# A change to a kernel

A Trainium2 kernel in Tile. Each change is traced through the code before it is run; then its result is given, and at the end why.

## The reference

~~~python
import jax, jax.numpy as jnp
from jax import lax
import numpy as np
D_MODEL = 1024
BATCH = 1
SEQ = 1024
DEPTH = 1
EPS = 1e-6
POOL_WINDOWS = (2, 4, 8, 16)
N_POOL_GROUPS = len(POOL_WINDOWS)
POOL_WIDTH = D_MODEL // 2
POOL_GC = POOL_WIDTH // N_POOL_GROUPS
HEAD_DIM = 64
N_Q_HEADS = (D_MODEL // 2) // HEAD_DIM
N_KV_HEADS = 2
GROUP = N_Q_HEADS // N_KV_HEADS
ATTN_WIDTH = N_Q_HEADS * HEAD_DIM
KV_WIDTH = N_KV_HEADS * HEAD_DIM
WINDOW = 128
BLOCK = 128
NEG_INF = -1e30
ROPE_THETA = 500000.0
ROT_DIM = HEAD_DIM // 4
N_BRANCHES = 2
GATE_WIDTH = N_BRANCHES * D_MODEL
IN_SPLITS = (POOL_WIDTH, POOL_WIDTH + ATTN_WIDTH, POOL_WIDTH + ATTN_WIDTH + KV_WIDTH,
             POOL_WIDTH + ATTN_WIDTH + 2 * KV_WIDTH)
IN_WIDTH = POOL_WIDTH + ATTN_WIDTH + 2 * KV_WIDTH + GATE_WIDTH
D_FF = 4 * D_MODEL
kernel_name = "hybrid_pool_swa_sink_gated_block"
def _rmsnorm(x, g):
    xf = x.astype(jnp.float32)
    r = lax.rsqrt(jnp.mean(xf * xf, axis=-1, keepdims=True) + EPS)
    return (xf * r * g.astype(jnp.float32)).astype(x.dtype)
def _partial_rotary(t, cos, sin):
    half = ROT_DIM // 2
    t1 = t[..., :half]
    t2 = t[..., half:ROT_DIM]
    c = cos[None, :, None, :].astype(t.dtype)
    s = sin[None, :, None, :].astype(t.dtype)
    return jnp.concatenate([t1 * c - t2 * s, t2 * c + t1 * s, t[..., ROT_DIM:]], axis=-1)
def _multiscale_pool(u, w_pool, pool_scale):
    B, S, _ = u.shape
    uf = u.astype(jnp.float32)
    cs = jnp.pad(jnp.cumsum(uf, axis=1), ((0, 0), (1, 0), (0, 0)))
    t = jnp.arange(S)
    pooled = []
    for gi, w in enumerate(POOL_WINDOWS):
        c = cs[..., gi * POOL_GC:(gi + 1) * POOL_GC]
        upper = c[:, 1:]
        lower = jnp.pad(c[:, :S + 1 - w], ((0, 0), (w - 1, 0), (0, 0)))
        count = jnp.minimum(t + 1, w).astype(jnp.float32)[None, :, None]
        pooled.append((upper - lower) / count)
    pooled = jnp.stack(pooled, axis=2)
    diff = (pooled - uf.reshape(B, S, N_POOL_GROUPS, POOL_GC)).astype(u.dtype)
    mixed = jnp.einsum('bsgc,gcd->bsgd', diff, w_pool)
    return mixed.reshape(B, S, POOL_WIDTH) * pool_scale
def _sliding_window_sink_attention(q, k, v, sinks):
    B, S = q.shape[0], q.shape[1]
    nb = S // BLOCK
    qb = q.reshape(B, nb, BLOCK, N_KV_HEADS, GROUP, HEAD_DIM)
    def with_prev(t):
        tb = t.reshape(B, nb, BLOCK, N_KV_HEADS, HEAD_DIM)
        prev = jnp.pad(tb[:, :-1], ((0, 0), (1, 0), (0, 0), (0, 0), (0, 0)))
        return jnp.concatenate([prev, tb], axis=2)
    kk = with_prev(k)
    vv = with_prev(v)
    scale = HEAD_DIM ** -0.5
    s = jnp.einsum('bnqhgd,bnkhd->bnhgqk', qb, kk).astype(jnp.float32) * scale
    qi = jnp.arange(BLOCK)[:, None]
    kj = jnp.arange(2 * BLOCK)[None, :]
    rel = qi + BLOCK - kj
    band = (rel >= 0) & (rel < WINDOW)
    has_prev = (jnp.arange(nb) > 0)[:, None, None] | (kj >= BLOCK)[None]
    valid = band[None] & has_prev
    s = jnp.where(valid[None, :, None, None], s, NEG_INF)
    sink = jnp.broadcast_to(sinks.astype(jnp.float32).reshape(1, 1, N_KV_HEADS, GROUP, 1, 1),
                            s.shape[:-1] + (1,))
    p = jax.nn.softmax(jnp.concatenate([s, sink], axis=-1), axis=-1)[..., :-1]
    o = jnp.einsum('bnhgqk,bnkhd->bnqhgd', p.astype(v.dtype), vv)
    return o.reshape(B, S, ATTN_WIDTH)
def setup_inputs(seed: int = 0) -> dict:
    key = jax.random.key(seed)
    ks = jax.random.split(key, 16)
    nrm = jax.random.normal
    f32 = jnp.float32
    def gain(k):
        return 1.0 + 0.1 * nrm(k, (DEPTH, D_MODEL), f32)
    return {
        "x": nrm(ks[0], (BATCH, SEQ, D_MODEL), f32),
        "g_mix_pre": gain(ks[1]),
        "w_in": nrm(ks[2], (DEPTH, D_MODEL, IN_WIDTH), f32) * D_MODEL ** -0.5,
        "b_in": 0.02 * nrm(ks[3], (DEPTH, IN_WIDTH), f32),
        "w_pool": nrm(ks[4], (DEPTH, N_POOL_GROUPS, POOL_GC, POOL_GC), f32) * POOL_GC ** -0.5,
        "pool_scale": 1.0 + 0.1 * nrm(ks[5], (DEPTH, POOL_WIDTH), f32),
        "attn_sinks": 0.5 * nrm(ks[6], (DEPTH, N_Q_HEADS), f32),
        "w_branch_pool": nrm(ks[7], (DEPTH, POOL_WIDTH, D_MODEL), f32) * POOL_WIDTH ** -0.5,
        "w_branch_attn": nrm(ks[8], (DEPTH, ATTN_WIDTH, D_MODEL), f32) * ATTN_WIDTH ** -0.5,
        "w_out": nrm(ks[9], (DEPTH, D_MODEL, D_MODEL), f32) * D_MODEL ** -0.5,
        "g_mix_post": gain(ks[10]),
        "g_mlp_pre": gain(ks[11]),
        "w_up": nrm(ks[12], (DEPTH, D_MODEL, D_FF), f32) * D_MODEL ** -0.5,
        "w_down": nrm(ks[13], (DEPTH, D_FF, D_MODEL), f32) * D_FF ** -0.5,
        "g_mlp_post": gain(ks[14]),
    }
def reference(x, g_mix_pre, w_in, b_in, w_pool, pool_scale, attn_sinks, w_branch_pool,
              w_branch_attn, w_out, g_mix_post, g_mlp_pre, w_up, w_down, g_mlp_post):
    B, S, _ = x.shape
    pos = jnp.arange(S, dtype=jnp.float32)
    inv_freq = ROPE_THETA ** (-jnp.arange(0, ROT_DIM, 2, dtype=jnp.float32) / ROT_DIM)
    ang = pos[:, None] * inv_freq[None, :]
    cos, sin = jnp.cos(ang), jnp.sin(ang)
    for l in range(DEPTH):
        h = _rmsnorm(x, g_mix_pre[l])
        proj = jnp.einsum('bsd,de->bse', h, w_in[l]) + b_in[l]
        u_pool, q, k, v, gates = jnp.split(proj, IN_SPLITS, axis=-1)
        y_pool = _multiscale_pool(u_pool, w_pool[l], pool_scale[l])
        q = _partial_rotary(q.reshape(B, S, N_Q_HEADS, HEAD_DIM), cos, sin)
        k = _partial_rotary(k.reshape(B, S, N_KV_HEADS, HEAD_DIM), cos, sin)
        v = v.reshape(B, S, N_KV_HEADS, HEAD_DIM)
        y_attn = _sliding_window_sink_attention(
            q.reshape(B, S, N_KV_HEADS, GROUP, HEAD_DIM), k, v, attn_sinks[l])
        g = jax.nn.sigmoid(gates.astype(jnp.float32)).astype(x.dtype)
        g_pool, g_attn = g[..., :D_MODEL], g[..., D_MODEL:]
        merged = (g_pool * jnp.einsum('bsc,cd->bsd', y_pool, w_branch_pool[l])
                  + g_attn * jnp.einsum('bsc,cd->bsd', y_attn, w_branch_attn[l]))
        mix = jnp.einsum('bsd,de->bse', merged, w_out[l])
        x = x + _rmsnorm(mix, g_mix_post[l])
        h2 = _rmsnorm(x, g_mlp_pre[l])
        ff = jnp.einsum('bsf,fd->bsd',
                        jnp.square(jax.nn.relu(jnp.einsum('bsd,df->bsf', h2, w_up[l]))), w_down[l])
        x = x + _rmsnorm(ff, g_mlp_post[l])
    return x
_drawn_inputs = setup_inputs
def setup_inputs(seed=0):
    import zlib
    import numpy as np
    out = dict(_drawn_inputs(seed))
    spreads = {}
    factors = {'b_in': 3.3, 'attn_sinks': 8.0}
    for name, (base, spread) in spreads.items():
        noise = np.random.default_rng([zlib.crc32(name.encode()), seed]).standard_normal(out[name].shape)
        drawn = base * np.exp(spread * noise) if base else spread * noise
        out[name] = __import__('jax').numpy.asarray(drawn.astype(out[name].dtype))
    for name, factor in factors.items():
        out[name] = (out[name] * factor).astype(out[name].dtype)
    return out
~~~

## The kernel

This version passes the check below. Parts that the changes do not touch are left out, as marked.

~~~python
import numpy as np
from contextlib import ExitStack
import concourse.bass as bass
import concourse.tile as tile
from concourse import mybir
from concourse._compat import with_exitstack
F32 = mybir.dt.float32
F32R = mybir.dt.float32r
AF = mybir.ActivationFunctionType
ALU = mybir.AluOpType
AX = mybir.AxisListType
P = 128
S = 1024
D = 1024
NT = S // P
NK = D // P
EPS = 1e-6
NEG = -1e30
WINDOWS = (2, 4, 8, 16)
# ... lines 20 to 30 left out
C_SIN = C_COS + NT * 8
C_CNT = C_SIN + NT * 8
C_N = C_CNT + 16
V_G = 0
V_BU = V_G + 8
V_BG = V_BU + 4
V_PS = V_BG + 16
V_ONE = V_PS + 4
V_N = V_ONE + 1
@with_exitstack
def block_kernel(ctx: ExitStack, tc, xt, x, consts, vecs, sinks, b_qkv, g_post, g_mlp, g_mlp_post,
                 w_qkv, w_u, w_g, w_pool, w_bp, w_ba, w_o, w_up, w_dn, x1_dram, spill, wbp_dram, f_dram, out):
    nc = tc.nc
    act, dve, pool, pe = nc.scalar, nc.vector, nc.gpsimd, nc.tensor
    cp = ctx.enter_context(tc.tile_pool(name="cp", bufs=1))
    bcp = ctx.enter_context(tc.tile_pool(name="bcp", bufs=2))
    st = ctx.enter_context(tc.tile_pool(name="st", bufs=3))
    wp = ctx.enter_context(tc.tile_pool(name="wp", bufs=6))
# ... lines 49 to 55 stand in the diff
        return f"{s}_{cnt[0]}"
    def stage(shape):
        return st.tile([P] + shape, F32, tag="st", name=nm("st"))
# ... lines 59 to 62 left out
    ga_ = ctx.enter_context(tc.tile_pool(name="ga", bufs=6))
# ... lines 64 to 71 left out
    def flat(t):
        return t.rearrange("p a b -> p (a b)")
    def f32(ap):
        return ap.bitcast(F32)
    def split(hi, lo, src, eng=dve, first=None):
        if first is None:
            act.copy(hi, src)
        else:
            first.tensor_copy(hi, src)
        eng.tensor_tensor(lo, src, f32(hi), ALU.subtract)
    def rsqrt(out_r, sums, n):
        s = small()
        act.activation(s[:, :n], sums, AF.Sqrt, scale=1.0 / D, bias=eps)
# ... lines 85 to 97 left out
    def rsqrt_sum(out_r, a, b, n=1):
        s = small()
        ms = small()
        if n == 1:
            act.activation(s[:, :1], a, AF.Sqrt, bias=b)
# ... lines 103 to 116 left out
    cst = cp.tile([P, C_N], F32, name="cst")
    vec = cp.tile([P, V_N], F32, name="vec")
# ... lines 119 to 161 left out
        src = xs[:, th * 512 + a:th * 512 + b]
# ... lines 163 to 170 left out
    for k in range(NK):
# ... lines 172 to 191 left out
        q = wslot([2, 512]) if k < 6 else ga_.tile([P, 2, 512], F32R, tag="ga", name=nm("wq"))
        if k % 2 == 0:
            wkv.append(ga_.tile([P, 2, 2, 256], F32R, tag="ga", name=nm("wkv")))
# ... lines 195 to 211 left out
        if k == 2:
            for i, t in later:
                scaled(xs_[i][1], t, vec[:, V_G + i:V_G + i + 1], 1, 0, 512)
        if k >= 5:
            square_row(k - 5)
    for n in range(3, NT):
        square_row(n)
    nc.sync.dma_start(cst, consts)
# ... lines 220 to 222 left out
    khi = at("khi", 1, [S], F32R)
    klo = at("klo", 1, [S], F32R)
# ... lines 225 to 227 left out
    def tf_of(n):
        if n not in tfs:
            tfs[n] = flat(yy.tile([P, 2, 512], F32, tag="y", name=nm("tf"))) if n in (2, 3, 7) else at("qkv", 3, [1024])
# ... lines 231 to 235 left out
    def rotate(n):
        tf = tf_of(n)
        t = tf[:, :768].rearrange("p (h d) -> p h d", d=HD)
        c = cst[:, C_COS + 8 * n:C_COS + 8 * n + 8].unsqueeze(1).unsqueeze(1).broadcast_to([P, 10, 2, 8])
        s = cst[:, C_SIN + 8 * n:C_SIN + 8 * n + 8].unsqueeze(1).unsqueeze(1).broadcast_to([P, 10, 2, 8])
# ... lines 241 to 246 left out
        eng.tensor_tensor(rot[:, :, 0, :], a[:, :, 0, :], b[:, :, 1, :], ALU.subtract)
        eng.tensor_tensor(rot[:, :, 1, :], a[:, :, 1, :], b[:, :, 0, :], ALU.add)
    vfs = {}
    def split_v(src, tag, bufs):
        t = at(tag, bufs, [6, HD], F32R)
        pool.memset(f32(t[:, ::5, :]), 0.0)
        split(t[:, 1::3, :], t[:, 2:4, :], src, pool, pool)
        return flat(t)
    def post_qkv(n):
        tf = tfs.pop(n)
# ... lines 257 to 262 left out
        split(qt[:, 0, :], qt[:, 1, :], bt)
        ks = slice(n * P, (n + 1) * P)
        split(khi[:, ks], klo[:, ks], bk[:, :P])
# ... lines 266 to 269 left out
        vs[n] = split_v(vf, "v", 4)
        if n:
# ... lines 272 to 277 stand in the diff
        return ap.unsqueeze(1).unsqueeze(1).broadcast_to([P, 2, 2, P])
    def score_all(n):
        for g in range(2):
            score(n, g)
    def score(n, g):
# ... lines 283 to 287 left out
        s4 = scores[n][:, :, 2 * g:2 * g + 2, :]
        sb = bank("sc", [2, 2, 256])
        for i in range(2):
            m = 2 * g + i
            for j, (qx, kx) in enumerate(((0, klo), (1, khi), (0, khi))):
# ... lines 293 to 296 left out
        act.copy(s4, sb[:, :, :, nk - P:nk])
        prev[n, g] = s4, sb[:, :, :, :P] if n else wide(neg)
    prev, soft = {}, {}
    def score_prev(n, g):
        s4, other = prev.pop((n, g))
        dve.copy_predicated(s4, wide(from_prev), other)
# ... lines 303 to 309 left out
    def softmax_exp(n, heads):
# ... lines 311 to 313 left out
        for h in heads:
            act.activation(s8[:, h], s8[:, h], AF.Exp, scale=SCALE, bias=nmx[:, h:h + 1], accum_out=den[:, h:h + 1])
    def softmax_scale(n):
        s8, nmx, es, den = soft.pop(n)
# ... lines 318 to 321 left out
    def attend_t(n):
        s8 = scores.pop(n)
        pt = [at("s4", 4, [NH, P], F32R) for _ in range(2)]
# ... lines 325 to 328 left out
        split(*(flat(t) for t in pt), bs.rearrange("p a b k -> p (a b k)"))
        probs[n] = pt, None
    def attend_own(n):
        if n:
            pt = probs[n][0]
            pc = [at("s4", 4, [NH, P], F32R) for _ in range(2)]
# ... lines 335 to 365 left out
    def load_w(src, shape):
        ws = stage(shape)
        nc.sync.dma_start(ws, src)
        hi, lo = wslot(shape), wslot(shape)
# ... lines 370 to 381 left out
    class Pairs:
# ... lines 383 to 389 left out
        def load(self, f, t=None):
            t = stage([NK, P]) if t is None else t
            nc.sync.dma_start(t, self.src[f])
            self.raw[f] = t
        def operand(self, p, i):
            r0, r1_ = self.raw[2 * p], self.raw.get(2 * p + 1)
            if i in (5, 6, 3):
                if p not in self.sums:
                    self.sums[p] = ga_.tile([P, 2, 4, P], F32, tag="ga", name=nm("ws"))
                    dve.tensor_tensor(self.sums[p][:, 0], r1_[:, :4], r1_[:, 4:], ALU.add)
                src, s2 = self.sums[p][:, 0], self.sums[p][:, 1]
# ... lines 401 to 414 left out
        def both(self, p, i, j, src, tile_):
            hi, lo = tile_([2, 4, P]), tile_([2, 4, P])
# ... lines 417 to 420 left out
            t = self.sums[p] = ga_.tile([P, 2, 4, P], F32, tag="ga", name=nm("ws"))
# ... lines 422 to 450 left out
        def start(self, p, b, src=None):
# ... lines 452 to 512 left out
    def ar(shape):
        return ga_.tile([P] + shape, F32R, tag="ga", name=nm("ar"))
    def half(p, i):
        if i == 1:
            gt.f0[p] = ga_.tile([P, S], F32, tag="ga", name=nm("f0"))
# ... lines 518 to 530 left out
    def load_wb(gi):
        ws = stage([D])
        nc.sync.dma_start(ws, w_bp[gi])
        def parts():
            hi, lo = wb[gi] = wslot([D]), wslot([D])
# ... lines 536 to 539 left out
    def wb_mm(gi):
        whi, wlo = wb[gi]
        t = ga_.tile([P, D], F32, tag="ga", name=nm("wt"))
        bs = [bank("mm") for _ in range(2)]
        for dj, b in enumerate(bs):
            if dj:
                yield 3 * 0.227
            for j, (ph, w) in enumerate(((0, whi), (1, whi), (0, wlo))):
                pe.matmul(b, wpts[0][:, ph, gi, :], w[:, dj * 512:(dj + 1) * 512], start=j == 0, stop=j == 2)
        for dj, b in enumerate(bs):
            act.copy(t[:, dj * 512:(dj + 1) * 512], b)
        nc.sync.dma_start(wbp_dram[:, :, gi, :].rearrange("m c n -> c m n"), t.rearrange("c (m n) -> c m n", n=P))
# ... lines 552 to 554 left out
    def f_spill(p):
        return u_dram[2 * p - 16] if p > 7 else z_dram[2 * p]
    def others():
        for n in range(4, NT):
            bq[n] = bank("mm")
            for k in range(NK):
                mm_q(n, k, bq[n])
                if n == NT - 1 and k == 3:
                    flush(between[0])
                    flush(between[1])
                if k == NK - 1:
                    pre_q(n)
                yield 3 * 0.227
            if n == 5:
                gt.load(2 * spilled[0])
                between[0].append(lambda: gt.operand(spilled[0], 1))
            bkv[n] = bank("mm", [1, 256])
            for k in range(NK):
                mm_kv(n, k)
                if k == NK - 1:
# ... lines 575 to 577 left out
        gt.load(2 * spilled[1])
        steps = [(p, i) for p in spilled + (6, 7) for i in (1, 2)]
        for j, (p, i) in enumerate(steps[:16]):
# ... lines 581 to 584 left out
            if i == 1:
                gt.load(2 * steps[j + 4][0])
            gi = 3 - j // 4
            if j in (0, 4, 9, 13):
                load_wb(gi)
            yield from half(p, i)
            if j % 4 == 3:
                flush(lazy)
                yield from wb_mm(gi)
    stream = others()
    owed = [0.0]
    def fill(t):
        owed[0] += t
        while owed[0] > 0:
            c = next(stream, None)
            if c is None:
                owed[0] = 0.0
# ... lines 602 to 627 stand in the diff
        gate_finish(m, f)
    def gate_finish(m, f):
        dve.tensor_tensor(f, f, rb, ALU.mult)
        if m >= 16:
            chains[m - 16] = f, 0
        else:
            gate_sigmoid(m, f)
    def gate_sigmoid(m, f):
        act.activation(f, f, AF.Sigmoid, bias=vec[:, V_BG + m:V_BG + m + 1])
        nc.scalar.dma_start(z_dram[m], f)
# ... lines 638 to 640 left out
    def gate_result():
        return flat(yy.tile([P, 2, 512], F32, tag="y", name=nm("z")))
    gt = Pairs([w_g[i] for i in range(16)] + [w_u[i] for i in range(4)], ar, gate_result, gate_first, gate_close,
# ... lines 644 to 650 left out
    def scale_gate(kt):
        a = raw_x[kt][0]
        act.activation(a, a, AF.Identity, scale=vec[:, V_G + kt:V_G + kt + 1])
    def sum_gate(kt):
        gb = vec[:, V_G + 4 + kt:V_G + 5 + kt]
        a0, a1, b0, b1 = (t[:, th * 512:(th + 1) * 512] for t in raw_x[kt] for th in range(2))
        dve.tensor_tensor(a0, a1, a0, ALU.subtract)
        dve.scalar_tensor_tensor(a1, b1, gb, a1, ALU.mult, ALU.subtract)
        dve.scalar_tensor_tensor(b1, b1, gb, a0, ALU.mult, ALU.subtract)
        dve.scalar_tensor_tensor(b0, b0, gb, b1, ALU.mult, ALU.subtract)
    def split_gate(kt, place):
        for names, src in zip((("T1", "T3"), ("T4", "T2")), raw_x.pop(kt)):
            hi, lo = place(), place()
            split(flat(hi), flat(lo), src)
            for i, n in enumerate(names):
                gt.X[n][kt] = hi[:, i, :], lo[:, i, :]
    for kt in range(4):
        for n, (k, th) in (("B11", (kt, 0)), ("B21", (4 + kt, 0)), ("B22", (4 + kt, 1))):
            gt.X[n][kt] = xs_[k][th]
    LOW, HIGH = range(4), range(4, 8)
    with tc.manual_schedule(engines={mybir.EngineType.PE, mybir.EngineType.DVE, mybir.EngineType.Activation}):
        rsqrt(r1, ssq[:, :NT], NT)
        make_rb()
        act.activation(warm, r1[:, :1], AF.Exp)
        for n in range(4):
# ... lines 676 to 681 stand in the diff
        pre_q(2)
        rotate(2)
        pre_q(3)
        rotate(3)
        post_qkv(0)
        fill(3.2)
        score_all(0)
# ... lines 689 to 694 stand in the diff
        softmax_exp(0, range(3))
        fill(2.5)
        score_all(1)
        softmax_exp(0, range(3, 8))
        score_prev(1, 0)
        score_prev(1, 1)
        fill(0.7)
        softmax_scale(0)
        post_qkv(2)
        softmax_max(1)
        wps = stage([4, P])
        nc.sync.dma_start(wps, w_pool)
        wpt = yy.tile([P, 2, 4, P], F32R, tag="y", name="wpt")
        split(wpt[:, 0], wpt[:, 1], wps)
        wpts.append(wpt)
        fill(3.7)
        for n in range(NT):
            attend_t(n)
            attend_own(n)
            flush(due[0])
            if n + 1 < NT:
                early = 1.0 if n > 2 else 0.0
                softmax_exp(n + 1, range(4))
                fill(early)
                softmax_exp(n + 1, range(4, 8))
                softmax_scale(n + 1)
                flush(lazy)
                fill((5.0 if n == 1 else 4.4) - early)
                hurry[0] = True
                fill(1.4)
                hurry[0] = False
# ... lines 726 to 733 left out
            flush(due[1])
            hurry[0] = n < NT - 3
            fill(1.2 if n < NT - 1 else 0.0)
            hurry[0] = False
            if n + 2 < NT:
                score_all(n + 2)
                score_prev(n + 2, 0)
                score_prev(n + 2, 1)
            flush(due[1])
            fill({5: 2.0, 6: 2.6, 7: 0.0}.get(n, 0.6))
            if n + 3 < NT:
                post_qkv(n + 3)
# ... lines 746 to 753 stand in the diff
                softmax_max(n + 2)
            if n:
                attend_sum(n - 1)
        gt.sums56(8)
        gt.sums37(8)
# ... lines 759 to 766 stand in the diff
    psum["pool"] = ctx.enter_context(tc.tile_pool(name="ps", bufs=4, space=bass.MemoryType.PSUM,
                                                reuse_waits="tile"))
    psum["bufs"] = {"at": 4, "mm": 4}
    gp_pool = tc.tile_pool(name="gp", bufs=17, reuse_waits="tile")
    gp = gp_pool.__enter__()
    def g32(shape):
        return gp.tile([P] + shape, F32, tag="g", name=nm("g"))
    def gr(shape):
        return gp.tile([P] + shape, F32R, tag="g", name=nm("gr"))
    def g_place():
        return g32([S])
    def load_f0(p):
        f = gt.f0[p] = ga_.tile([P, S], F32, tag="ga", name=nm("f0")) if 1 <= p <= 7 else g32([S])
        nc.sync.dma_start(f, f_spill(p))
        if p not in (6, 7):
            nc.gpsimd.dma_start(f[:, :512], f_spill(p)[:, 512:], accum_op=ALU.add)
    def xp_tile(shape):
        return xp.tile([P] + shape, F32R, tag="x", name=nm("wx"))
    def load_pair_of(p):
        gt.load(2 * p)
        gt.load(2 * p + 1, xp.tile([P, NK, P], F32, tag="x", name=nm("r1")) if p < 6 and p % 2 == 0 else g32([NK, P]))
    with tc.manual_schedule(engines={mybir.EngineType.PE, mybir.EngineType.DVE, mybir.EngineType.Activation,
                                     mybir.EngineType.SP}):
        load_x(1, lambda: flat(yy.tile([P, 2, 512], F32, tag="y", name=nm("xr"))))
        load_x(2, g_place)
        gt.m1(6, bank("mm"), ga_.tile([P, S], F32, tag="ga", name=nm("f0")))
        gt.split37(8, wslot)
        gt.split56(8, wslot)
        gt.m1(7, bank("mm"), ga_.tile([P, S], F32, tag="ga", name=nm("f0")))
        gt.sums56(9)
        gt.sums37(9)
        for p in (6, 7):
            gt.m2(p)
            nc.sync.dma_start(f_spill(p), gt.f0.pop(p))
# ... lines 801 to 806 left out
        held = g32([2, 512])
# ... lines 808 to 814 left out
        load_x(3, lambda: flat(yy.tile([P, 2, 512], F32, tag="y", name=nm("xr"))))
# ... lines 816 to 837 left out
    def early_sums(p):
        f1 = f1s[p] = gate_result()
# ... lines 840 to 848 left out
    def early_third(p):
        f0 = gt.f0[p]
        dve.tensor_tensor(f0[:, 512:], f0[:, 512:], held[:, p - 8, :], ALU.add)
        gate_close(2 * p, gt.f0.pop(p))
    attn_raw, attn = {}, {}
    def attn_load(th, kh):
        t = attn_raw[th, kh] = xp.tile([P, 2, 512], F32, tag="x", name=nm("ya"))
        nc.sync.dma_start(t, y_dram[2 * kh:2 * kh + 2, :, th * 512:(th + 1) * 512].rearrange("m p q -> p m q"))
    def attn_hi(name, o, tile_):
        attn[name] = hi, _ = tile_([2, 512]), tile_([2, 512])
        act.copy(flat(hi), flat(attn_raw[o]))
    def attn_lo(name, o):
        hi, lo = attn[name]
        dve.tensor_tensor(flat(lo), flat(attn_raw[o]), flat(f32(hi)), ALU.subtract)
    def attn_block(name, o, tile_):
        attn_hi(name, o, tile_)
# ... lines 865 to 875 stand in the diff
    V, U = slice(512, 1024), slice(0, 512)
    with tc.manual_schedule(engines=MANUAL):
# ... lines 878 to 882 left out
        gt.mm(gt.chain[0], 0, 6, after=True)
# ... lines 884 to 889 left out
        gt.mm(gt.chain[0], 0, 7, after=True)
        gt.split37(1, wslot)
        for p in range(1, 7):
            load_f0(p + 1)
            load_pair_of(p + 1)
# ... lines 895 to 900 stand in the diff
            dve.tensor_tensor(f1[:, V], f1[:, V], e, ALU.add)
            if p == 1:
                gate_finish(17, f1s.pop(8))
            gt.mm(c, p, 6, after=True)
# ... lines 905 to 912 stand in the diff
            gt.mm(b, p - 1, 4, after=True)
            act.copy(f1[:, U], b)
# ... lines 915 to 926 left out
            if p == 1:
                gate_finish(19, f1s.pop(9))
# ... lines 929 to 934 left out
    def gate_load(m):
        t = g32([S])
        nc.sync.dma_start(t, z_dram[m])
        return t
    za, ba_raw, ba_sums, ba_w, ba_z = [], {}, {}, {}, {}
    ba_first, ba_chain, ba_fifth, ba_f = {}, {}, {}, {}
# ... lines 941 to 960 stand in the diff
    def ba_split(p):
        for a, b, items in ((0, 4, (1, 2)), (4, 6, (4,))):
            t = wslot([2, b - a, P])
            split(flat(t[:, 0]), flat(t[:, 1]), flat(ba_raw[p][:, a:b]))
            ba_put(p, items, t[:, 0], t[:, 1])
    def ba_sums_hi(p):
        hi = wslot([NK, P])
        act.copy(flat(hi), flat(ba_sums[p]))
        ba_sums[p] = ba_sums[p], hi
    def ba_sums_lo(p):
        q, hi = ba_sums.pop(p)
        lo = wslot([NK, P])
        dve.tensor_tensor(flat(lo), flat(q), flat(f32(hi)), ALU.subtract)
        ba_put(p, (5, 6, 3, 7), hi, lo)
    def ba_mm(b, p, i, after=False):
        w, xo = ba_w.pop((p, i)), attn[OPERAND[i]]
        for kt in range(2):
            for j, (wh, xh) in enumerate(PASSES):
# ... lines 979 to 984 left out
    def ba_m2(p):
        b, z = ba_first.pop(p), ba_z[p][0]
        ba_mm(b, p, 2, after=True)
        dve.tensor_tensor(z[:, U], z[:, U], b, ALU.mult)
    def ba_m6(p):
        ba_f[p] = ga_.tile([P, S], F32, tag="ga", name=nm("fv"))
# ... lines 991 to 1001 left out
    def ba_m4(p):
        b, z = ba_chain.pop(p), ba_z[p][1]
        ba_mm(b, p, 4, after=True)
        dve.tensor_tensor(z[:, U], z[:, U], b, ALU.mult)
    def ba_m3(p):
        b, z, f = ba_fifth.pop(p), ba_z[p][0], ba_f.pop(p)[:, U]
        ba_mm(b, p, 3, after=True)
        dve.tensor_tensor(f, f, b, ALU.add)
        dve.tensor_tensor(z[:, V], z[:, V], f, ALU.mult)
    with tc.manual_schedule(engines=MANUAL):
        c, e, f0 = gt.chain.pop(6), gt.fifth.pop(6), gt.f0.pop(6)
        f1, g0, g1 = gate_result(), gt.f0.pop(7), gate_result()
        u2, b6 = g0[:, V], bank("at")
        gt.mm(b6, 7, 6)
# ... lines 1016 to 1021 stand in the diff
        gt.mm(c, 6, 4, after=True)
        dve.tensor_tensor(u2, u2, b6, ALU.add)
# ... lines 1024 to 1026 left out
        gt.mm(e, 6, 3, after=True)
        dve.tensor_tensor(f1, f1, rb, ALU.mult)
        attn_hi("B21", (0, 1), yp_tile)
# ... lines 1030 to 1038 left out
        attn_lo("B21", (0, 1))
        attn_sum((0, 1), (0, 1), (1, 1))
        ba_split(0)
        gt.mm(b7, 7, 4, after=True)
# ... lines 1043 to 1047 left out
        ba_sum(1)
        ba_load(2)
        ba_m1(0)
        gt.mm(b5, 7, 3, after=True)
# ... lines 1052 to 1057 left out
        for p in range(4):
            if p:
# ... lines 1060 to 1065 left out
                if p < 3:
                    ba_gates(p + 1)
                    ba_sum(p + 1)
                if p == 1:
                    ba_load(3)
            ba_m2(p)
            if p:
# ... lines 1073 to 1078 stand in the diff
            if p == 0:
                attn_block("T4", (0, 1), yp_tile)
                dve.tensor_tensor(g0, g0, rb, ALU.mult)
# ... lines 1082 to 1093 left out
    def parts(hi, lo):
        return hi, lo
    def flip(dst, src):
        act.activation(dst, src, AF.Identity, scale=-1.0)
    def split_half(tile_, src):
        t = tile_([2, 512])
        split(t[:, 0, :], t[:, 1, :], src)
        return t[:, 0, :], t[:, 1, :]
    def merged(m):
        zp = zm[m]
        first, second = zp[:, :512], zp[:, 512:]
        if m < 4:
            if m % 2 == 0:
                s3raw.append(ga_.tile([P, 2, 512], F32, tag="ga", name=nm("s3")))
            Am["A11"][m] = split_half(gr, first)
            dve.tensor_tensor(s3raw[m // 2][:, m % 2, :], first, second, ALU.subtract)
        else:
            k = m - 4
            s2, s1 = zm[k][:, :512], zm[k][:, 512:]
            Am["A12"][k] = split_half(ar, first)
            dve.tensor_tensor(s1, second, s1, ALU.subtract)
            dve.tensor_tensor(s2, s2, s1, ALU.add)
    def sum4(k):
        first = zm[4 + k][:, :512]
        dve.tensor_tensor(first, zm[k][:, :512], first, ALU.subtract)
    def wo_rows(c, h, j):
        return w_o[4 * h + 2 * c:4 * h + 2 * c + 2].rearrange("k p n -> p k n")[:, :, 512 * j:512 * j + 512]
    def wo_split(name, c, src, tile_):
        hi, lo = tile_(name + "h"), tile_(name + "l")
        split(hi, lo, flat(src))
        Wm.setdefault(name, [None] * 4)
        for i in range(2):
            Wm[name][2 * c + i] = hi[:, i * 512:(i + 1) * 512], lo[:, i * 512:(i + 1) * 512]
    def wo_raw(name, c, tile_):
        h, j = {"B11": (0, 0), "B12": (0, 1), "B21": (1, 0), "B22": (1, 1)}[name]
        t = tile_([2, 512])
        nc.sync.dma_start(t, wo_rows(c, h, j))
        return t
    def wo_add(t, name, c):
        h, j = {"B11": (0, 0), "B12": (0, 1), "B21": (1, 0), "B22": (1, 1)}[name]
        nc.gpsimd.dma_start(t, wo_rows(c, h, j), accum_op=ALU.add)
# ... lines 1135 to 1140 left out
    def bp_load(m):
        wraw_of[m] = stage([4, P])
        nc.sync.dma_start(wraw_of[m], wbp_dram[m])
    def bp_split(m):
        t = wslot([2, 4, P])
        w_of[m] = t[:, 0], t[:, 1]
        split(*w_of[m], wraw_of.pop(m))
    def bp_mul(m):
        zp = gate_of.pop(m)
        for th in range(2):
            sl = slice(th * 512, (th + 1) * 512)
            dve.tensor_tensor(zp[:, sl], zp[:, sl], bs_of[m][th], ALU.mult)
        dve.tensor_tensor(zp, zp, za[m], ALU.add)
        zm.append(zp)
    b11 = {}
    with tc.manual_schedule(engines=MANUAL):
# ... lines 1157 to 1160 left out
        for m in range(8):
            if m < 7:
                gate_of[m + 1] = gate_load(m + 1)
            if m < 6:
# ... lines 1165 to 1176 stand in the diff
                merged(m - 1)
            if m == 1:
                q1 = [wo_raw("B11", c, wraw) for c in range(2)]
                for c in range(2):
                    wo_add(q1[c], "B12", c)
            if m in (4, 5):
                b11[m - 4] = wo_raw("B11", m - 4, stage)
# ... lines 1184 to 1194 left out
    b21 = [wo_raw("B21", c, stage) for c in range(2)]
    def mean_sq(src_halves, junk_halves):
        a = small(2, "sq")
        for i in range(2):
            act.activation(junk_halves[i], src_halves[i], AF.Square, scale=ROOT_D, accum_out=a[:, i:i + 1])
# ... lines 1200 to 1206 left out
    hs = [None] * NT
    ct, sq2 = [None] * NT, [None] * NT
    def wo_mm(bs, a, w, after=False):
        for t in range(4):
            for k in range(4):
                for j, (ah, wh) in enumerate(PASSES):
# ... lines 1213 to 1215 left out
    osq = sp.tile([P, 2, NT], F32, tag="osq", name="osq", bufs=1)
    nsq = sp.tile([P, NT], F32, tag="nsq", name="nsq", bufs=1)
    orr = sp.tile([P, NT], F32, tag="orr", name="orr", bufs=1)
    ort = sp.tile([P, 7, NT], F32, tag="ort", name="ort", bufs=1)
    def out_sq(n, h):
        act.activation(junk_b[:, :512], ct[n][:, h * 512:(h + 1) * 512], AF.Square, scale=ROOT_D,
# ... lines 1222 to 1235 left out
    def load_res(n):
        xres[n] = g32([D])
# ... lines 1238 to 1263 left out
        tmp = ga_.tile([P, 2, 512], F32, tag="ga", name=nm("tt"))
# ... lines 1265 to 1267 left out
        act.activation(t3, b12, AF.Identity, scale=g1)
# ... lines 1269 to 1277 left out
    def both_splits(n1, n2, kt, src):
        hi, lo = (yy.tile([P, 2, 512], F32R, tag="y", name=nm(n1)) if kt == 0 else
# ... lines 1280 to 1288 left out
    def up_close0(m, f):
        act.activation(f[:, 512:], f[:, 512:], AF.Relu)
        act.activation(f, f, AF.Square)
        def store():
            g = f_odd.pop(m + 1)
            t = g32([2, 512])
            s4 = (g32([S]) if m < 2 * NF0 else bcp.tile([P, S], F32, tag="bc", name=nm("s4")))[:, :512]
# ... lines 1296 to 1324 left out
    with tc.manual_schedule(engines=MANUAL):
# ... lines 1326 to 1333 left out
                wo_split("B21", 0, b21[0], wo_tile)
            elif t == 1:
                wo_split("B21", 1, b21[1], wo_tile)
# ... lines 1337 to 1342 left out
        def s12(k):
            hi, lo = gr([D]), gr([D])
# ... lines 1345 to 1445 left out
    def w_block(name, s_):
        h, dj = B_OF[name]
        return w_rows[s_, h][:, :, dj * 512:(dj + 1) * 512]
# ... lines 1449 to 1509 left out
    up.rest(0, ga_.tile([P, S], F32, tag="ga", name="f1_first"), b6, b7, bank("at"), done=(6, 7),
            b4=bank("mm"))
    for p in range(1, NP):
# ... lines 1513 to 1545 left out
        stores.pop(0)()
        if last:
            up.rest(p, g32([S]), b6, bank("mm"), bank("at"), done=(6,))
            stores.pop(0)()
# ... lines 1550 to 1553 left out
        up.m7(p, g32([S]))
# ... lines 1555 to 1560 left out
    rpool = tc.tile_pool(name="rp", bufs=24, side="right", reuse_waits="tile")
    rp = rpool.__enter__()
    dl = ctx.enter_context(tc.tile_pool(name="dl", bufs=16, reuse_waits="tile"))
    def acc4(name):
        return [dl.tile([P, 512], F32, tag="acc", name=nm(name), bufs=16) for _ in range(4)]
    def raw_tile():
        return dl.tile([P, 2, 512], F32, tag="raw", name=nm("raw"), bufs=4)
    sq = sp.tile([P, 2, NT], F32, tag="fsq", name="fsq", bufs=1)
    rr = sp.tile([P, NT], F32, tag="frr", name="frr", bufs=1)
    junk = dl.tile([P, 512], F32, tag="junk", name="junk", bufs=1)
    res, xf = {}, {}
    def resident(name, s_):
        t = rp.tile([P, 2, 512], F32, tag="w", name=nm(name))
        nc.sync.dma_start(t, w_block(name, s_))
        res[name, s_] = t
    def streamed(name, s_):
        t = raw_tile()
        nc.sync.dma_start(t, w_block(name, s_))
        return t
    def operands(i, s_):
        if i == 1 and s_ in early_raw:
            ft, wt = early_raw[s_]
        else:
            ft = stage([2, 512]) if (i, s_) == (1, 3) else raw_tile()
            nc.sync.dma_start(ft, f_block(A_OF[i], s_))
            if i == 1:
# ... lines 1587 to 1589 left out
                wt = res["B11", s_]
            elif i == 5:
                resident("B12", s_)
                wt = res["B11", s_]
                dve.tensor_tensor(wt, res["B12", s_], wt, ALU.subtract)
            elif i == 2:
                wt = streamed("B21", s_)
            elif i == 3:
                resident("B22", s_)
                wt = res["B22", s_]
            elif i == 6:
                wt = res["B11", s_]
                dve.tensor_tensor(wt, res["B22", s_], wt, ALU.subtract)
            elif i == 7:
# ... lines 1604 to 1610 stand in the diff
        else:
            fo = wslot([2, 512]), wslot([2, 512])
            wo_ = ar([2, 512]), ar([2, 512])
        split(*fo, ft)
        split(*wo_, wt)
        opers[i, s_] = fo, wo_
    def down_mm(i, s_, bs, after, order, last=(NS - 1, 1)):
        for s2, k2, t in order:
            fo, wo_ = opers[i, s2]
            for j, (fh, wh) in enumerate(PASSES):
                pe.matmul(bs[t], fo[fh][:, k2, t * P:(t + 1) * P], wo_[wh][:, k2, :],
                          start=not after and s2 == 0 and k2 == 0 and j == 0,
                          stop=(s2, k2) == last[:2] and j == 2, skip_group_check=after)
    def fin_sq(n, dj, v):
        squared.append(act.activation(junk, v, AF.Square, scale=ROOT_D, accum_out=sq[:, dj, n:n + 1]))
# ... lines 1626 to 1631 left out
    def read_x1(n, t):
        nc.sync.dma_start(flat(t), x1_dram[n])
        with tc.issue_after(squared[-1].ins):
            act.activation(flat(t), flat(t), AF.Identity, scale=ort[:, 4, n:n + 1])
        xf[n] = t
    def load_x1(n):
        read_x1(n, rp.tile([P, 2, 512], F32, tag="w", name=nm("xf")))
    def square_x1(n):
        t = flat(raw_tile())
        nc.sync.dma_start(t, x1_dram[n])
        act.activation(t, t, AF.Square, scale=ROOT_D, accum_out=nsq[:, n:n + 1])
# ... lines 1643 to 1650 left out
    def fin_out(n, hv):
        if n not in xf:
            read_x1(n, stage([2, 512]))
        for dj in (1, 0):
            o = xf[n][:, dj, :]
            dve.scalar_tensor_tensor(o, hv[dj][n % 4], rr[:, n:n + 1], o, ALU.mult, ALU.add)
            (nc.scalar if dj and n == NT - 1 else nc.sync).dma_start(out[n][:, dj * 512:(dj + 1) * 512], o)
    def last_tile(i, n, b, order):
# ... lines 1659 to 1661 left out
        for h, o in ((0, b[:, :256]), (1, b2)):
            c = slice(h * 256, (h + 1) * 256)
            for s2, k2, _ in order:
                fo, wo_ = opers[i, s2]
                for j, (fh, wh) in enumerate(PASSES):
# ... lines 1667 to 1697 left out
    for j, (i, s_) in enumerate(steps):
# ... lines 1699 to 1755 left out
        if i == 7:
            add_eps(slice(4, NT), 1)
            for n in range(4, NT):
# ... lines 1759 to 1763 left out
def _layout(inputs):
# ... lines 1765 to 1779 left out
    ang = np.arange(S, dtype=f)[:, None] * inv[None, :].astype(f)
    for col, t in ((C_COS, np.cos(ang)), (C_SIN, np.sin(ang))):
        consts[:, col:col + NT * 8] = t.reshape(NT, P, 8).transpose(1, 0, 2).reshape(P, NT * 8)
    consts[:, C_CNT:C_CNT + 16] = (f(1.0) / np.arange(1, 17, dtype=f))[None, :]
# ... lines 1784 to 1790 left out
    return [
        ("xt", c(x.T).reshape(NK, P, S)),
        ("x", x.reshape(NT, P, D)),
# ... lines 1794 to 1800 left out
        ("w_qkv", c(np.concatenate([q, w_in[:, 1024:1280]], axis=1)).reshape(NK, P, 768)),
# ... lines 1802 to 1805 left out
        ("w_ba", fm(a["w_branch_attn"][0].reshape(NH, HD, D)[list(HEAD_ORDER)].reshape(512, D), 8)),
        ("w_o", a["w_out"][0].reshape(NK, P, D)),
# ... lines 1808 to 1810 left out
def kernel(**inputs):
# ... lines 1812 to 1814 left out
    arrays, args = {}, []
    for name, arr in _layout(inputs):
# ... lines 1817 to 1823 stand in the diff
    with tile.TileContext(nc) as tc:
        block_kernel(tc, *args, x1, spill, wbp, fd, out)
    r = run_bass_kernel_spmd(nc, [arrays], core_ids=[0])
    return r.results[0]["out_0_dram"].reshape(1, S, D)
~~~

## The check

Each version is built for the chip and then run in the instruction-level simulator with its race detector on. The run must end, and the outputs must be finite and agree with the reference within bounds. A version can fail by a data race, a semaphore race, a deadlock, NaN or inf, wrong values, a read of memory that it has not written, or a refusal by the build. The simulator fills memory that was never written with NaN and refuses most reads of bytes that still belong to an earlier tile. Tile gives a tile its slot at its first write; tiles of one tag take their slots in the order in which the code first writes them, while other ready work may be reordered; a deadlock over slots is found when the kernel is built.

## Change 1, to the kernel above

~~~diff
--- before.py
+++ after.py
@@ -49,7 +49,7 @@
     sp = ctx.enter_context(tc.tile_pool(name="sp", bufs=3))
     psa_pool = tc.tile_pool(name="psa", bufs=1, space=bass.MemoryType.PSUM)
     psum = {"pool": psa_pool.__enter__(), "bufs": {"sc": 2, "mm": 4}}
-    z_dram, y_dram, u_dram = (spill[i:j] for i, j in ((0, 16), (16, 20), (20, 24)))
+    z_dram, y_dram, u_dram, s_dram = (spill[i:j] for i, j in ((0, 16), (16, 20), (20, 24), (24, 28)))
     cnt = [0]
     def nm(s):
         cnt[0] += 1
@@ -272,6 +272,23 @@
             dv = at("df", 1, [2, HD])
             pool.tensor_tensor(dv, vf, vfs.pop(n - 1), ALU.subtract)
             dvs[n] = split_v(dv, "dv", 3)
+    pre = {}
+    def presum_load(h):
+        a, b = pre[h] = stage([2, 2, 256]), stage([2, 2, 256])
+        for t, c in ((a, 0), (b, 2)):
+            for i in range(2):
+                nc.sync.dma_start(t[:, i].rearrange("p m (k n) -> p m k n", n=P),
+                                  w_ba[4 * h + i:4 * h + i + 3:2, :, c:c + 2, :].rearrange("m p k n -> p m k n"))
+    def presum(h):
+        (a11, a21), (a12, a22) = ([flat(t[:, i]) for i in range(2)] for t in pre[h])
+        dve.tensor_tensor(a22, a21, a22, ALU.add)
+        dve.tensor_tensor(a21, a11, a21, ALU.subtract)
+        dve.tensor_tensor(a11, a22, a11, ALU.subtract)
+        dve.tensor_tensor(a12, a12, a11, ALU.subtract)
+    def presum_store(h):
+        a, b = pre.pop(h)
+        for j, t in enumerate((b[:, 1], a[:, 0], b[:, 0], a[:, 1])):
+            nc.sync.dma_start(s_dram[2 * h:2 * h + 2, :, 256 * j:256 * j + 256].rearrange("m p c -> p m c"), t)
     scores = {}
     SCALE = HD ** -0.5
     def wide(ap):
@@ -602,26 +619,37 @@
                 return
             owed[0] -= c
     chains = {}
+    def chain_start(gi):
+        f = chains[gi][0]
+        act.activation(f, f, AF.Identity, bias=vec[:, V_BU + gi:V_BU + gi + 1])
+        chains[gi] = f, 1
+    def chain_steps(gis):
+        for gi in gis:
+            f, step = chains[gi]
+            w = WINDOWS[gi]
+            if gi % 2 == 0:
+                t = g32([S])
+            elif 2 * step < w:
+                t = ga_.tile([P, S], F32, tag="ga", name=nm("t"))
+            else:
+                t = gate_result()
+            dve.tensor_tensor(t[:, step:], f[:, step:], f[:, :S - step], ALU.add)
+            dve.tensor_copy(t[:, :step], f[:, :step])
+            if step == 1:
+                act.activation(f, f, AF.Identity, scale=-1.0 * w)
+                nc.sync.dma_start(u_dram[gi], f)
+            chains[gi] = t, 2 * step
     pool_raw = {}
-    def chain_start(gi):
-        w, f, step = WINDOWS[gi], chains[gi][0], 1
-        act.activation(f, f, AF.Identity, bias=vec[:, V_BU + gi:V_BU + gi + 1])
-        src = f
-        while step < w:
-            t = ga_.tile([P, S], F32, tag="ga", name=nm("t"))
-            pool.tensor_tensor(t[:, step:], src[:, step:], src[:, :S - step], ALU.add)
-            pool.tensor_copy(t[:, :step], src[:, :step])
-            src, step = t, 2 * step
-        chains[gi] = f, src
-    def chain_end(gi):
-        w, (f, t) = WINDOWS[gi], chains.pop(gi)
-        act.activation(t[:, w - 1:], t[:, w - 1:], AF.Identity, scale=1.0 / w)
-        pool.tensor_tensor(t[:, :w - 1], t[:, :w - 1], cst[:, C_CNT:C_CNT + w - 1], ALU.mult)
-        pool.tensor_tensor(f, t, f, ALU.subtract)
-        pool_raw[gi] = f
+    def pool_diff(gi):
+        w, (t, step) = WINDOWS[gi], chains.pop(gi)
+        dve.scalar_tensor_tensor(t[:, :w - 1], t[:, :w - 1], 1.0 * w, cst[:, C_CNT:C_CNT + w - 1], ALU.mult, ALU.mult)
+        nc.gpsimd.dma_start(t, u_dram[gi], accum_op=ALU.add)
+        pool_raw[gi] = t
     def pool_split(gi, tile_):
-        ysp[gi] = [flat(tile_([2, 512])) for _ in range(2)]
-        split(*ysp[gi], pool_raw.pop(gi))
+        hi, lo = ysp[gi] = [flat(tile_([2, 512])) for _ in range(2)]
+        t, r = pool_raw.pop(gi), 1.0 / WINDOWS[gi]
+        act.activation(hi, t, AF.Identity, scale=r)
+        dve.scalar_tensor_tensor(lo, t, r, f32(hi), ALU.mult, ALU.subtract)
     def gate_first(f, b):
         act.copy(f, b)
     def gate_close(m, f):
@@ -676,6 +704,7 @@
             pre_kv(n)
         pre_q(0)
         rotate(0)
+        presum_load(0)
         fill(5.7)
         pre_q(1)
         rotate(1)
@@ -689,6 +718,8 @@
         score_prev(0, 0)
         score_prev(0, 1)
         softmax_max(0)
+        presum(0)
+        presum_store(0)
         fill(1.7)
         post_qkv(1)
         fill(0.7)
@@ -746,8 +777,6 @@
             if n == 4:
                 load_x(0, lambda: at("qkv", 3, [S]))
                 gt.load(16, at("qkv", 3, [NK, P]))
-            if n == NT - 1:
-                gt.load(19, ga_.tile([P, NK, P], F32, tag="ga", name=nm("r19")))
             if n == 6:
                 gt.load(17, yy.tile([P, NK, P], F32, tag="y", name="r17"))
             if n + 2 < NT:
@@ -759,8 +788,9 @@
         fill(1e3)
         flush(between[0])
         flush(between[1])
+        gt.load(18)
+        gt.load(19)
         gt.operand(7, 2)
-        gt.load(18)
         attend_sum(NT - 1)
     ap_pool.__exit__(None, None, None)
     psa_pool.__exit__(None, None, None)
@@ -865,11 +895,12 @@
         attn_lo(name, o)
     def attn_sum(dst, a, b):
         d, a, b = (flat(attn_raw[o]) for o in (dst, a, b))
-        pool.tensor_tensor(d, a, b, ALU.subtract)
+        dve.tensor_tensor(d, a, b, ALU.subtract)
     ORDER = ((0, 0), (1, 0), (1, 1), (0, 1))
     def yp_tile(shape):
         return xp.tile([P] + shape, F32R, tag="x", name=nm("yp"))
-    STARTS = {1: 1, 2: 3, 3: 0, 4: 2}
+    STARTS, STEPS = {1: 1, 2: 3, 3: 0, 4: 2}, {3: (1, 1), 4: (0, 3), 5: (3, 3), 6: (3, 2)}
+    DIFFS = {4: 1, 5: 0}
     ysp = {}
     MANUAL = {mybir.EngineType.PE, mybir.EngineType.DVE, mybir.EngineType.Activation,
               mybir.EngineType.Pool}
@@ -895,6 +926,9 @@
             if p == 5:
                 for o in ORDER:
                     attn_load(*o)
+            chain_steps(STEPS.get(p, ()))
+            if p in DIFFS:
+                pool_diff(DIFFS[p])
             b, c, e = gt.chain[p - 1], gt.chain[p], gt.fifth.pop(p - 1)
             f0, f1 = gt.f0.pop(p - 1), gate_result()
             act.copy(f1[:, V], b)
@@ -905,8 +939,6 @@
             gt.sums56(p + 1)
             gt.sums37(p + 1)
             act.copy(gt.f0[p][:, V], c)
-            if p - 1 in STARTS:
-                chain_end(STARTS[p - 1])
             if p in STARTS:
                 chain_start(STARTS[p])
             gt.split56(p + 1, xp_tile if p < 6 else ar)
@@ -941,20 +973,13 @@
     def ba_load(p):
         t = ba_raw[p] = stage([NK, P])
         nc.sync.dma_start(t[:, :4], w_ba[2 * p])
-        for i in range(2):
-            nc.sync.dma_start(t[:, 4 + 2 * i:6 + 2 * i], w_ba[2 * p + 1][:, 2 - 2 * i:4 - 2 * i])
+        nc.sync.dma_start(t[:, 4:6], w_ba[2 * p + 1][:, 2:])
+    def ba_sum(p):
+        q = ba_sums[p] = stage([NK, P])
+        nc.sync.dma_start(flat(q), s_dram[p])
     def ba_gates(p):
         ba_z[p] = gate_load(8 + 2 * p), gate_load(9 + 2 * p)
         za.extend(ba_z[p])
-    def ba_sum(p):
-        t, q = ba_raw[p], stage([NK, P])
-        a11, a12, a22, a21 = (t[:, 2 * i:2 * i + 2] for i in range(4))
-        s1, s2, s3, s4 = (q[:, 2 * i:2 * i + 2] for i in range(4))
-        pool.tensor_tensor(s1, a21, a22, ALU.add)
-        pool.tensor_tensor(s2, s1, a11, ALU.subtract)
-        pool.tensor_tensor(s3, a12, s2, ALU.subtract)
-        pool.tensor_tensor(s4, a11, a21, ALU.subtract)
-        ba_sums[p] = q
     def ba_put(p, items, hi, lo):
         for j, i in enumerate(items):
             ba_w[p, i] = tuple(t[:, 2 * j:2 * j + 2] for t in (hi, lo))
@@ -1016,6 +1041,8 @@
         ba_load(0)
         ba_load(1)
         ba_sum(0)
+        chain_steps((2,))
+        pool_diff(3)
         act.copy(f1[:, V], c)
         dve.tensor_tensor(f1[:, V], f1[:, V], e, ALU.add)
         gt.operand(7, 4)
@@ -1073,6 +1100,8 @@
                 ba_m3(p - 1)
             if p == 0:
                 dve.tensor_tensor(u2, u2, b5, ALU.add)
+                chain_steps((2,))
+                pool_diff(2)
             else:
                 pool_split(POOLS[p - 1], gr if p == 3 else yp_tile)
             ba_m6(p)
@@ -1165,12 +1194,12 @@
                 bp_load(m + 2)
             bs_of[m] = bank("mm"), bank("mm")
             mm_fm(bs_of[m], *w_of[m], lambda k, hl, th: ysp[k][hl][:, th * 512:(th + 1) * 512], 4)
-            if m == 0:
+            if m:
+                bp_mul(m - 1)
+            else:
                 bp_split(1)
                 ba_m4(3)
                 ba_m3(3)
-            else:
-                bp_mul(m - 1)
             if 0 < m < 7:
                 bp_split(m + 1)
             if m:
@@ -1604,7 +1633,8 @@
                 wt = res["B12", s_]
                 dve.tensor_tensor(wt, res["B22", s_], wt, ALU.subtract)
             else:
-                wt = streamed("B21", s_)
+                wt = rp.tile([P, 2, 512], F32, tag="w", name=nm("B21"))
+                nc.sync.dma_start(wt, w_block("B21", s_))
                 dve.tensor_tensor(wt, wt, res["B11", s_], ALU.subtract)
         if i == PRODUCTS[-1] and s_ >= NS - 2:
             fo, wo_ = ([rp.tile([P, 2, 512], F32R, tag="w", name=nm("hold")) for _ in range(2)] for _ in range(2))
@@ -1817,7 +1847,7 @@
         arrays[f"in_{name}_dram"] = np.ascontiguousarray(arr)
         args.append(nc.dram_tensor(f"in_{name}_dram", arr.shape, F32, kind="ExternalInput").ap())
     x1 = nc.dram_tensor("x1_dram", (NT, P, D), F32, kind="Internal").ap()
-    spill = nc.dram_tensor("spill_dram", (24, P, S), F32, kind="Internal").ap()
+    spill = nc.dram_tensor("spill_dram", (28, P, S), F32, kind="Internal").ap()
     wbp = nc.dram_tensor("wbp_dram", (8, P, 4, P), F32, kind="Internal").ap()
     fd = nc.dram_tensor("f_dram", (NF // 2, P, 7, 512), F32, kind="Internal").ap()
     out = nc.dram_tensor("out_0_dram", (NT, P, D), F32, kind="ExternalOutput").ap()
~~~

### Trace

1. Hunks in order.
   - 49: `s_dram` = `spill[24:28]`.
   - 272: adds `presum_load`, `presum`, `presum_store`, using two `stage` tiles of 4 KiB per partition.
   - 602: window chains move to `chain_steps` and `pool_diff` on DVE, with `u_dram` and an accumulating DMA. `pool_split` now scales.
   - 676, 689: calls `presum_load(0)`, `presum(0)`, `presum_store(0)`.
   - 746, 759: raw tile 19 moves from tag "ga" to `stage`.
   - 865: `attn_sum` moves to DVE; `STEPS` and `DIFFS` are new.
   - 895, 905: chain calls move.
   - 941: `ba_load` loads six columns; `ba_sum` loads `s_dram[p]`.
   - 1016, 1073: the last chain steps and diffs.
   - 1165: the branch is reordered.
   - 1604: the B21 tile comes from `rp`, tag "w".
   - 1817: spill grows to 28 rows.

2. Hunks 49 and 1817. Rows 24 to 27 exist, each [128, 1024], so `s_dram[0..3]` is in bounds. `f_spill` reaches only `u_dram[0]`, `u_dram[2]` and z rows, so it does not overlap `s_dram`.

3. `presum_load(0)`: for i=0, `w_ba[0:3:2]` is rows 0 and 2; for i=1, `w_ba[1:4:2]` is rows 1 and 3. Tile `a` holds column blocks 0:2 and `b` holds 2:4. `t[:, i]` is [P, 2, 256], viewed as [P, 2, 2, 128], matching the source shape.

4. Does `presum` compute the old sums? Old: s1 = a21+a22, s2 = s1-a11, s3 = a12-s2, s4 = a11-a21. New: a22 becomes s1, a21 becomes s4 (from the unmodified a11), a11 becomes s2, a12 becomes s3. The store tuple `(b[:, 1], a[:, 0], b[:, 0], a[:, 1])` is s1, s2, s3, s4 at columns 0, 256, 512, 768. That is the old order of `q`, so the arithmetic is right for the rows it covers.

5. Which rows does it cover? `s_dram[2 * h:2 * h + 2]` with h=0 writes rows 0 and 1. Rows 2 and 3 need h=1, whose sources are `w_ba` rows 4 to 7. The helpers are new in this diff, so their calls can only stand on added lines. The added calls are `presum_load(0)`, `presum(0)` and `presum_store(0)`, each once and outside any loop: they follow `rotate(0)` and `softmax_max(0)`, which come before `for n in range(NT)`. Does an omitted line call h=1? Omitted lines are unchanged, and hunk offsets add up (+17 after 272, +28 after 602, 29 at 689, 31 at 746, 29 at 759, 25 at 1016), so no hunk is missing. No call with h=1 exists.

6. Are rows 2 and 3 read? `ba_sum(0)` and `ba_sum(1)` are printed explicitly. In `for p in range(4)`, under `if p:` and `if p < 3:`, stands `ba_sum(p + 1)`. Trip p=1 gives `ba_sum(2)`, trip p=2 gives `ba_sum(3)`, and trip p=3 gives none. Each issues `nc.sync.dma_start(flat(q), s_dram[p])`. Formerly the sums came from `ba_raw[p]`, which was loaded for every p. Now `s_dram[2]` and `s_dram[3]`, that is spill rows 26 and 27, have no writer anywhere: `z_dram`, `y_dram` and `u_dram` end at row 24, and `spill` is an Internal tensor that starts unwritten.

7. Does the data matter? `ba_sums_hi` copies it, `ba_sums_lo` subtracts, and `ba_put(p, (5, 6, 3, 7), hi, lo)` makes matmul weights. Products 3, 5, 6 and 7 for p=2 and p=3 then use unwritten bytes. The fault is certain on every schedule.

8. Could anything fail earlier? Chain order by trips: p=1 `chain_start(1)`; p=2 start 3; p=3 steps (1,1), then start 0; p=4 steps (0,3), diff 1, start 2; p=5 steps (3,3), diff 0; p=6 steps (3,2). Later come step 2 with diff 3, then step 2 with diff 2. Group 1 reaches 4, group 0 reaches 2, group 3 takes 1, 2, 4, 8 to 16, and group 2 takes 1, 2, 4 to 8. Every window is complete before its diff.

9. Values: the first w-1 columns become sum·w/(t+1); adding -w·f and scaling by 1/w gives sum/(t+1) - f. The other columns give sum/w - f. These are the old values, and powers of two scale exactly.

10. Is the accumulating DMA ordered and legal? It is issued from `nc.gpsimd`, the engine the Trainium skill requires for accumulation (DMA page). It reads `u_dram[gi]` after the tracked store of `f` and updates `t` after tracked DVE writes. The in-place ScalarE scaling of `f` follows both DVE readers by tile dependencies. `load_f0` of pairs 8 and 9 is on omitted lines; any such read precedes the overwrite in code order.

11. Slots. Both presum tiles fit in three `stage` slots and are released after `presum_store(0)`. `gt.load(18)` and `gt.load(19)` come before `gt.operand(7, 2)`; SP is not in that block's manual list, and the operand does not need tile 19, so a waiting load alone makes no cycle. "ga", "y" and "g" occupancy through the chain steps rests on omitted lines. Whether it forms a slot cycle cannot be counted, but no printed line shows one.

12. Others. `attn_sum` has SBUF operands only, legal on DVE. `ba_load` fills blocks 0:6, and `ba_split` reads 0:4 and 4:6, so blocks 6:8 are no longer read there. In hunk 1165 `bp_mul(m - 1)` still runs for every m>0. The B21 tile in `rp` is written by its DMA before the subtraction; room among 24 slots rests on omitted lines.

13. Forecast. The certain fault is the missing second half: `ba_sum(2)` should be the first read of `s_dram[2]`, which nothing wrote. NaN would be its consequence, so the unwritten read ranks first. A slot deadlock at build remains a lesser possibility.

Verdict before the run: it reads memory that it has not written, or goes out of bounds (chance of passing: 3 in 100).

### Result

The version produced NaN or inf.

~~~text
NonfiniteError: spill_dram has 131072 nan elements, 100%
~~~

## Trying a fix

Steps 5 to 7 found this fault: the only calls are for h=0, so `s_dram[2]` and `s_dram[3]` have no writer. The 131072 NaN elements named for `spill_dram` equal 128 × 1024, one whole row, as `ba_sum(2)` reads. A second half, h=1, is owed.

~~~diff
--- before.py
+++ after.py
@@ -721,6 +721,9 @@
         presum(0)
         presum_store(0)
+        presum_load(1)
         fill(1.7)
         post_qkv(1)
+        presum(1)
+        presum_store(1)
         fill(0.7)
         softmax_exp(0, range(3))
~~~

With h=1 the loads take `w_ba` rows 4, 6 and 5, 7, and the store fills `s_dram[2:4]`, so all four rows have a writer before `ba_sum`. Two more tiles pass through the three `stage` slots: one may wait for a store of the first half, which waits for nothing later. The remaining risk is a slot cycle from the two added tiles, or a value fault further on, resting on left-out lines, that the NaN stop hid. Chance of passing: 85 in 100.

The patched version passed the check.

The pass confirms that the missing h=1 half was the fault and that no second fault stopped the run; the patched version was not run on a chip. The patch cures the fault and keeps the whole change. Another place before `ba_sum(2)` may serve too, if the slots allow it. The other hunks passed together, and none is proven alone.

## Why change 1 failed

The deciding rule, that memory must be written before it is read, comes from the check's description; which rows have a writer comes from the code. Before the change each `ba_sum(p)` took its operands from `ba_raw[p]`, which `ba_load(p)` had filled for the same p, and the printed code calls `ba_load` for each of the four p, so every sum had written operands.

A chip would be harmed too (not run): products 3, 5, 6 and 7 for p=2 and p=3 would take leftover DRAM bytes as weights.

The trace in hindsight. Steps 5 and 6 decided it. Step 13 placed the unwritten read first with NaN as its consequence, and the check reported it under that second name. Step 4's sums and step 8's window counts hold. Step 11 left the "ga", "y" and "g" slots and step 12 the `rp` slots to omitted lines; since the first run reached a NaN report, no slot deadlock stopped the build. That message did not settle the later chain and DVE changes; the patched version keeps them and passed in the simulator.

To carry over. When a per-iteration computation is replaced by a load from a DRAM scratch filled ahead by a helper, list every row index that the loop reads and match each to an actual call of the helper that stores it.
